# A change to a kernel

A Trainium2 kernel in raw Bass. Each change is traced through the code before it is run; then its result is given, and at the end why.

## The inputs

From the reference program:

~~~python
D_MODEL = 1024
BATCH = 1
SEQ = 512
DEPTH = 2
CHUNK = 64
Q_BLOCK = 128
N_MIXERS = 2
DIFF_HEADS = 8
DIFF_HEAD_DIM = D_MODEL // (2 * DIFF_HEADS)
SB_HEADS = 16
SB_HEAD_DIM = D_MODEL // SB_HEADS
N_GROUPS = 4
EXPERTS_PER_GROUP = 8
N_EXPERTS = N_GROUPS * EXPERTS_PER_GROUP
TOP_K = 2
EXPERT_HIDDEN = D_MODEL // 2
MOE_BLOCK = 128
RMS_EPS = 1e-6
SUBLN_EPS = 1e-5
MEM_LEN = 256
EPS = 1e-6
GLA_HEADS = 4
GLA_DV = 96
GLA_DK = 48
GLA_QK = GLA_HEADS * GLA_DK
GLA_WIDTH = GLA_HEADS * GLA_DV
GLA_GATE_RANK = 16
GLA_TAU = 16.0
GLA_CHUNK = 64
CONV_WIDTH = 256
CONV_K = 3
MLA_HEADS = 6
MLA_NOPE = 64
MLA_ROPE = 32
MLA_V = 64
MLA_Q_RANK = 256
MLA_KV_RANK = 256
MLA_WIDTH = MLA_HEADS * MLA_V
ROPE_BASE = 10000.0
D_MIX = GLA_WIDTH + CONV_WIDTH + MLA_WIDTH
MEM_HEADS = 4
MEM_HEAD_DIM = 128
MEM_INNER = MEM_HEADS * MEM_HEAD_DIM
IN_WIDTH = sum(IN_SPLITS)
_drawn_inputs = setup_inputs
def setup_inputs(seed=0):
    out = dict(first_inputs(seed))
    for name, value in second_inputs(seed + 1).items():
        if name != "x":
            out[name + "_2"] = value
    return out
def setup_inputs(seed=0):
    import zlib
    import numpy as np
    out = dict(_drawn_inputs(seed))
    spreads = {}
    factors = {'norm1_g': 3.373,
     'diff_lambda_k1': 8.0,
     'diff_lambda_q2': 8.0,
     'diff_subln_g': 3.934,
     'router_group_b': 5.185,
     'router_expert_b': 3.932,
     'gla_b_gate_2': 8.0,
     'gla_norm_2': 5.772,
     'mla_q_norm_2': 8.0,
     'mla_kv_norm_2': 8.0,
     'norm_xattn_2': 8.0,
     'norm_mem_2': 8.0,
     'norm_final_2': 2.826}
    for name, (base, spread) in spreads.items():
        noise = np.random.default_rng([zlib.crc32(name.encode()), seed]).standard_normal(out[name].shape)
        drawn = base * np.exp(spread * noise) if base else spread * noise
        out[name] = __import__('jax').numpy.asarray(drawn.astype(out[name].dtype))
    for name, factor in factors.items():
        out[name] = (out[name] * factor).astype(out[name].dtype)
    return out
~~~

## The kernel

This version passes the check below. Parts that the changes do not touch are left out, as marked.

~~~python
import math
from contextlib import ExitStack
import numpy as np
import concourse.bass as bass
from concourse import mybir
F32 = mybir.dt.float32
F32R = mybir.dt.float32r
I32 = mybir.dt.int32
ALU = mybir.AluOpType
ACT = mybir.ActivationFunctionType
AX = mybir.AxisListType.X
P = 128
D = 1024
S = 512
T = S // P
KD = D // P
DEPTH = 2
BANK = 512
BANKS = 8
SLOTS = 4
SLOT = 4096
# ... lines 22 to 24 left out
DIFF_LAMBDA_INIT = 0.8 - 0.6 * math.exp(0.0)
SB_HEADS = 16
HD = 64
# ... lines 28 to 38 left out
MEM = 256
MT = MEM // P
GH, GDK, GDV, CHUNK = 4, 48, 96, 64
GQK, GV = GH * GDK, GH * GDV
CW = 256
MH, NOPE, ROPE, MV = 6, 64, 32, 64
MQ = NOPE + ROPE
RANK = 256
XH, XD = 4, 128
# ... lines 48 to 91 left out
        self.kind, self.arg, self.fill, self.load, self.turn, self.residual = kind, arg, fill, load, turn, residual
        self.scaled, self.grouped, self.tiles_before = scaled, grouped, tiles_before
        self.updates = updates
def attention_steps(heads, ahead, per_head):
    steps = heads * T
    order = [(what, 0) for what in per_head]
    for s in range(steps + ahead + 1):
# ... lines 99 to 104 left out
        if s > ahead:
            order.append(("values", s - ahead - 1))
    return order
# ... lines 108 to 115 stand in the diff
    numbered = [what_s for what_s in diff_order() if what_s[0] != "mod_rest"]
    return {what_s: n for n, what_s in enumerate(numbered)}
def gla_fill(stage, what, h, part=0):
    first = stage.fill + 16
# ... lines 120 to 125 left out
_T0 = 6.28125
_T1 = float(np.float32(np.floor((2 * math.pi - _T0) * 2 ** 20) / 2 ** 20))
# ... lines 128 to 136 stand in the diff
        kinds += [("mod", layer), ("norm", ("first1", layer)), ("qkv", layer),
                  ("diff" if layer == 0 else "stick", layer)]
# ... lines 139 to 143 left out
    for layer in range(DEPTH):
        kinds += [("norm", ("mix", layer)), ("project", layer), ("latent_up", layer), ("latent", layer),
                  ("gla", layer), ("conv", layer), ("mtrans", layer), ("mix_out", layer),
                  ("norm", ("xattn", layer)), ("xq", layer), ("norm", ("mem", layer)), ("xkv", layer),
# ... lines 148 to 161 stand in the diff
    }
    plan, last_reader, fill, seen, residual, updates, scaled, grouped, tiles = [], [], 0, {}, None, 0, 0, 0, 0
    for kind, arg in kinds:
# ... lines 165 to 178 left out
        if kind in ("attn_out", "mix_out", "x_out"):
            residual = ("fills", fill)
        if kind in ("combine", "final"):
# ... lines 182 to 185 left out
def build_program(nc, x, c, norm1_g, norm2_g, ada_w, ada_b, diff_w_in, diff_w_out,
# ... lines 187 to 192 left out
    _, table_at = shape_constants()
    TABLE_WIDTH = tables.shape[1]
    plan, last_reader = plan_stages()
    ctx = ExitStack()
    with ctx:
        def sbuf(name, shape, dtype=F32):
            return ctx.enter_context(nc.sbuf_tensor(name, shape, dtype))
        def semaphore(name):
            return ctx.enter_context(nc.semaphore(name))
# ... lines 202 to 206 left out
        HT, HT_R = twofold("normed_by_feature", [P, KD, S])
        BIGA, BIGA_R = twofold("projections", [P, T * 3136])
        RING, RING_R = twofold("weight_ring", [P, SLOTS, SLOT])
        X = sbuf("residual", [P, T, D])
        GB = sbuf("gates", [P, 2, D])
        SCR, SCR_R = twofold("scratch", [P, 6144])
        CON = sbuf("constants", [P, TABLE_WIDTH])
        COLS = sbuf("columns", [P, 4, KD])
        GCOL = sbuf("gain_columns", [P, 10, KD])
        PS = ctx.enter_context(nc.psum_tensor("banks", [P, BANKS, BANK], F32))
# ... lines 217 to 224 left out
        ones = const("ones")
# ... lines 226 to 230 left out
        LAMV = sbuf("lambda_vectors", [P, 4, HD])
        LAM = sbuf("lambda", [P, 8])
        SUBG = sbuf("subln_gain", [P, 2])
        MODC = sbuf("modulation_columns", [P, 4, KD])
        CCOL = sbuf("condition", [P, 4, KD])
        RW = sbuf("router_weights", [P, KD, GROUPS + EXPERTS])
        RB = sbuf("router_bias", [P, GROUPS + EXPERTS])
        WTS = sbuf("expert_weights", [P, 2, T])
        TABI = sbuf("slot_table", [P, 2, TABLE], I32)
        CTRL = sbuf("block_experts", [1, MAX_BLOCKS + 8], I32)
# ... lines 241 to 251 stand in the diff
        at = table_at["alibi"][0]
# ... lines 253 to 259 stand in the diff
        slot_loaded = [semaphore(f"slot_loaded{n}") for n in range(SLOTS)]
        inputs_in = semaphore("inputs_in")
# ... lines 262 to 264 left out
        def full_wait(eng, n):
            eng.wait_ge(bank_full[n % BANKS], n // BANKS + 1)
        def drained_wait(eng, n):
            eng.wait_ge(bank_drained[n % BANKS], n // BANKS + 1)
        def free_wait(eng, n):
            if n >= BANKS:
                eng.wait_ge(bank_drained[n % BANKS], n // BANKS)
        def loaded_wait(eng, u):
            eng.wait_ge(slot_loaded[u % SLOTS], 16 * (u // SLOTS + 1))
        def bank(n):
            return PS[:, n % BANKS, :]
        def slot(u, width, k=KD):
            return RING[:, u % SLOTS, 0:k * width].rearrange("p (k n) -> p k n", k=k)
        def residual_wait(eng, stage, t=None):
# ... lines 279 to 282 left out
            if how == "updates":
                eng.wait_ge(residual_written, n - T + 1 + tiles[-1])
            else:
                for tile in tiles:
                    drained_wait(eng, n + 2 * tile)
                    drained_wait(eng, n + 2 * tile + 1)
        residual_written = semaphore("residual_written")
        act_prepared = semaphore("act_prepared")
        dve_prepared = semaphore("dve_prepared")
        sumsq_ready = semaphore("sumsq_ready")
        rstd_ready = semaphore("rstd_ready")
        xn_ready = semaphore("xn_ready")
# ... lines 295 to 304 stand in the diff
        group_normed = semaphore("group_normed")
        negmax_ready = semaphore("negmax_ready")
# ... lines 307 to 346 left out
        late_inputs_in = semaphore("late_inputs_in")
# ... lines 348 to 378 left out
        Y2 = BIGA[:, 0:8192].rearrange("p (j t n) -> p j t n", j=2, t=T)
        PART = SLOT // 2
        PART_AT = [RING[:, n // 2, PART * (n % 2):PART * (n % 2 + 1)] for n in range(2 * SLOTS)]
# ... lines 382 to 392 stand in the diff
        VM = SCR[:, 4608:6144].rearrange("p (t h n) -> p t h n", t=T, h=MH)
        XQT = BIGA[:, 0:2048].rearrange("p (h s) -> p h s", h=XH)
        XKT = BIGA[:, 2048:3072].rearrange("p (h s) -> p h s", h=XH)
# ... lines 396 to 426 left out
        def gate_piece(n):
# ... lines 428 to 430 left out
            first = (GV if j == 1 else 0) + half * width
# ... lines 432 to 462 left out
        def gains(stage):
            which, layer = stage.arg
# ... lines 465 to 470 left out
            return X, T, GCOL[:, {"mix": 4, "xattn": 6}[which] + layer, :], None
        def lane_columns(stage, k):
            if stage.arg[0] == "first2":
# ... lines 474 to 479 stand in the diff
        STICK_AT = [0, 512, 1024, 896]
        STICK_N = [S - P * kt for kt in range(T)]
# ... lines 482 to 484 left out
        def soft_plan(stage):
            if stage.kind == "latent":
                order = attention_steps(MH, AHEAD, ("turn_q", "turn_k"))
                return order, MH, float(MQ) ** -0.5, lambda i: P * (i + 1), MV, GV + CW
            order = attention_steps(XH, AHEAD, ())
            return order, XH, float(XD) ** -0.5, lambda i: MEM, XD, 0
        def by_row(w, n0, n1):
            return w[:, n0:n1].rearrange("(p k) n -> p k n", p=P)
        def by_chunk(w, n0, n1):
            return w[:, n0:n1].rearrange("(k p) n -> p k n", p=P)
        def weight_loads(stage):
            loads = whole_loads(stage)
# ... lines 497 to 505 stand in the diff
            if stage.kind == "attn_out":
                w = diff_w_out[0] if layer == 0 else sb_w_out[0]
                return [(BANK, KD, by_chunk(w, n * BANK, (n + 1) * BANK)) for n in range(2)]
# ... lines 509 to 528 left out
        def product_after(stage, steps=1):
            after = plan[plan.index(stage) + steps]
            return after if after.units else None
# ... lines 532 to 540 stand in the diff
            for n, v in enumerate((diff_lambda_q1, diff_lambda_k1, diff_lambda_q2, diff_lambda_k2)):
                late.append((LAMV[:, n, :], v[0].partition_broadcast(P)))
            for n, g in enumerate((norm1_g, norm2_g, norm_mix_2, norm_xattn_2, norm_mem_2)):
                for layer in range(DEPTH):
                    if n == 1:
                        late.append((GCOL[:, 2 * n + layer, :].rearrange("p (h k) -> p h k", h=2), g[layer].rearrange("(h p k) -> p h k", h=2, p=P)))
                    else:
                        late.append((GCOL[:, 2 * n + layer, :], g[layer].rearrange("(p k) -> p k", p=P)))
            assert (len(first), len(late)) == (N_FIRST, N_LATE)
            for dst, src in first:
# ... lines 551 to 568 stand in the diff
                    by_lane = RW.rearrange("p (h k) n -> p h k n", h=2)
# ... lines 570 to 574 left out
                    sp.dma_start(RB[:, 0:GROUPS], router_group_b[layer].partition_broadcast(P)).then_inc(router_in, 16)
                    sp.dma_start(RB[:, GROUPS:], router_expert_b[layer].rearrange("g e -> (g e)").partition_broadcast(P)).then_inc(router_in, 16)
                if stage.kind == "final":
                    residual_wait(sp, stage)
                    g = final_norm_g if stage.arg == 0 else norm_final_2
                    sp.dma_start(GB[:, 0, :], g.partition_broadcast(P)).then_inc(gain_in, 16)
# ... lines 581 to 585 left out
                if stage.kind == "project":
# ... lines 587 to 590 left out
                    sp.dma_start(GN[:, :], gla_norm_2[layer].partition_broadcast(P)).then_inc(mixer_in, 16)
                    sp.dma_start(CWT[:, :, :], conv_w_2[layer].partition_broadcast(P)).then_inc(mixer_in, 16)
                    sp.dma_start(RG[:, 0, :], mla_q_norm_2[layer].rearrange("(p k) -> p k", p=P)).then_inc(mixer_in, 16)
                    sp.dma_start(RG[:, 1, :], mla_kv_norm_2[layer].rearrange("(p k) -> p k", p=P)).then_inc(mixer_in, 16)
                for n, load in enumerate(weight_loads(stage)):
# ... lines 596 to 599 left out
                    if u == SLOTS:
# ... lines 601 to 613 stand in the diff
                if stage.kind == "experts":
# ... lines 615 to 644 left out
        def _(pe):
            def fill_done(last, n):
                last.then_inc(bank_full[n % BANKS], 1)
            pe.wait_ge(inputs_in, 16 * N_FIRST)
            for stage in plan:
# ... lines 650 to 670 stand in the diff
                        n = f0 + k
                        free_wait(pe, n)
# ... lines 673 to 677 left out
                def unit_ready(i):
                    loaded_wait(pe, u0 + 2 * i + 1)
# ... lines 680 to 694 left out
                if stage.kind == "qkv":
                    for j in range(24):
                        if j % 4 == 0:
                            w_high, w_low = unit_ready(j // 4)
                        cols = slice((j % 4) * P, (j % 4 + 1) * P)
# ... lines 700 to 705 left out
                if stage.kind in ("xq", "xkv"):
                    norm_fill = f0 - KD
                    if stage.kind == "xq":
                        cols, v_tiles = S, 0
                    else:
                        cols, v_tiles = MEM, MT
# ... lines 712 to 721 left out
                    for t in range(v_tiles):
                        n = f0 + XH + t
                        if t == 0:
                            loaded_wait(pe, u0 + 1)
                            w = slot(u0 + 1, BANK)
                        free_wait(pe, n)
# ... lines 728 to 730 left out
                if stage.kind == "diff":
                    for n in range(f0 - BANKS, f0):
                        drained_wait(pe, n)
# ... lines 734 to 745 stand in the diff
                        n = made[what, s]
                        h, i = divmod(s, T)
                        rows = slice(i * P, (i + 1) * P)
                        free_wait(pe, n)
# ... lines 750 to 756 left out
                        if what == "values":
                            drained_wait(pe, made["turned", s])
# ... lines 759 to 814 left out
                if stage.kind in ("attn_out", "mix_out") and stage.units:
                    units = [unit_ready(0)]
                    for t in range(T):
                        cols = slice(t * P, (t + 1) * P)
# ... lines 819 to 935 left out
                if stage.kind in ("latent", "xattn"):
# ... lines 937 to 942 left out
                    made = {what_s: n for n, what_s in enumerate(order, f0)}
# ... lines 944 to 970 left out
                if stage.kind == "gla":
# ... lines 972 to 1004 left out
                    def outputs(h, n):
# ... lines 1006 to 1008 left out
                        for t in range(T):
                            cols = slice(t * GDV, (t + 1) * GDV)
# ... lines 1011 to 1017 left out
                    for h in range(GH):
# ... lines 1019 to 1030 left out
                        for t in range(T):
                            cols = slice(t * P, (t + 1) * P)
# ... lines 1033 to 1051 left out
        def _(act):
            own = [0]
            def settle(instruction):
                own[0] += 1
                instruction.then_inc(act_done, 1)
                act.wait_ge(act_done, own[0])
            def drained(instruction, n):
                instruction.then_inc(bank_drained[n % BANKS], 1)
            def unit_high(stage, i):
                if i == stage.units:
# ... lines 1062 to 1080 stand in the diff
                    src, tiles = (X, T) if stage.kind == "final" else gains(stage)[0:2]
                    if src is not X:
                        act.wait_ge(late_inputs_in, 16 * (N_LATE + stage.arg[1] + 1))
# ... lines 1084 to 1089 left out
                if stage.kind == "norm":
                    _, tiles, gain, shift = gains(stage)
                    if stage.arg[0] == "first2":
                        for t in range(T):
                            act.wait_ge(xn_ready, stage.tiles_before + t + 1)
# ... lines 1095 to 1100 stand in the diff
                            full_wait(act, n)
                            bias = 0.0 if shift is None else shift[:, k:k + 1]
                            drained(act.activation(HT[:, k, 0:tiles * P], bank(n)[:, 0:tiles * P], ACT.Identity, bias=bias, scale=gain[:, k:k + 1]), n)
                        if product_after(stage):
                            drained_wait(act, n)
                            act.copy(HT_HIGH[:, k, :], HT[:, k, :]).then_inc(chunk_high, 1)
# ... lines 1107 to 1120 left out
                if stage.kind == "diff":
                    made = {what_s: f0 + n for what_s, n in diff_fills().items()}
# ... lines 1123 to 1227 left out
                if stage.kind in ("latent", "xattn"):
                    order, heads, scale, span, dv, _ = soft_plan(stage)
                    made = {what_s: n for n, what_s in enumerate(order, f0)}
# ... lines 1231 to 1296 left out
        def _(pool):
            own = [0]
            def settle(instruction):
                own[0] += 1
                instruction.then_inc(pool_done, 1)
                pool.wait_ge(pool_done, own[0])
# ... lines 1303 to 1305 left out
            def silu_piece(stage, n):
                j, t, cols, gate, room = gate_piece(n)
# ... lines 1308 to 1314 left out
            def past_only(buf, done):
                for at in STICK_AT:
# ... lines 1317 to 1332 stand in the diff
                if stage.kind == "latent_up":
                    pool.wait_ge(squares_ready, squares_before(stage) + 1)
# ... lines 1335 to 1399 left out
        def _(dve):
            own = [0]
            def settle(instruction):
                own[0] += 1
                instruction.then_inc(dve_done, 1)
                dve.wait_ge(dve_done, own[0])
            def drained(instruction, n):
                instruction.then_inc(bank_drained[n % BANKS], 1)
            def unit_low_half(stage, i):
# ... lines 1409 to 1411 left out
                loaded_wait(dve, u + 1)
                dve.tensor_tensor(rounded_slot(u, width), slot(u, width), rounded_slot(u + 1, width).bitcast(F32), ALU.subtract).then_inc(unit_low, 1)
            def chunk_low_half(product, k):
                dve.wait_ge(chunk_high, product.splits_before + k + 1)
                dve.tensor_tensor(HT_LOW[:, k, :], HT[:, k, :], HT_HIGH[:, k, :].bitcast(F32), ALU.subtract).then_inc(chunk_low, 1)
            dve.wait_ge(inputs_in, 16 * N_FIRST)
            dve.wait_ge(act_prepared, 1)
# ... lines 1419 to 1465 stand in the diff
                        src_ap, dst = bank(n)[:, 0:tiles * P], HT[:, k, 0:tiles * P]
                        if shift is None:
                            drained(dve.tensor_scalar(dst, src_ap, gain[:, k:k + 1], None, ALU.mult), n)
                        else:
                            drained(dve.tensor_scalar(dst, src_ap, gain[:, k:k + 1], shift[:, k:k + 1], ALU.mult, ALU.add), n)
# ... lines 1471 to 1478 left out
                if stage.kind == "qkv":
# ... lines 1480 to 1487 left out
                    for j in range(1, 8, 2):
                        n = f0 + 16 + j
                        full_wait(dve, n)
                        drained(dve.tensor_copy(V[:, j % T, (j // T) * BANK:(j // T + 1) * BANK], bank(n)), n)
# ... lines 1492 to 1506 stand in the diff
                            if r >= 3:
                                full_wait(dve, made["turned", r - 3])
                            for m in range(2):
                                n = made[f"map{m}", r]
                                full_wait(dve, n)
                                drained(dve.scalar_tensor_tensor(SA(r)[:, m, 0:L], const("alibi")[:, S - L:S], slope, bank(n)[:, 0:L], ALU.mult, ALU.add), n)
                            for m in range(2):
                                drained_wait(dve, made[f"map{m}", r])
                            dve.tensor_reduce(MX[:, r % 3, :], SA(r)[:, :, 0:L], AX, ALU.max, negate=True).then_inc(negmax_ready, 1)
                        s = r - 1
                        if s >= 0:
                            L = P * (s % T + 1)
                            dve.wait_ge(diff_exp, 2 * (s + 1))
                            settle(dve.reciprocal(RCP[:, s % 3, :], SUM[:, s % 3, :]))
                            settle(dve.tensor_tensor(RCP[:, s % 3, 1:2], RCP[:, s % 3, 1:2], LAM[:, 5:6], ALU.mult))
# ... lines 1522 to 1529 stand in the diff
                        if g >= 2:
# ... lines 1531 to 1556 left out
                if stage.kind in ("otrans", "mtrans", "xtrans"):
                    for c in range(1, XH if stage.kind == "xtrans" else KD, 2):
                        n = f0 + c
                        full_wait(dve, n)
                        if stage.kind == "otrans":
                            drained(dve.tensor_scalar(HT[:, c, :], bank(n), SUBG[:, 1:2], None, ALU.mult), n)
                        else:
                            drained(dve.tensor_copy(HT[:, c, :], bank(n)), n)
                        if product_after(stage):
                            chunk_low_half(product_after(stage), c - 1)
                            chunk_low_half(product_after(stage), c)
# ... lines 1568 to 1575 stand in the diff
                            cols = slice(half * BANK, (half + 1) * BANK)
                            full_wait(dve, n)
                            if stage.kind == "attn_out":
                                gated_y = SCR[:, 5120 + half * BANK:5120 + (half + 1) * BANK]
                                settle(dve.tensor_tensor(gated_y, bank(n), GB[:, 0, cols], ALU.mult))
                                drained(dve.tensor_tensor(X[:, t, cols], X[:, t, cols], gated_y, ALU.add), n)
                            else:
                                drained(dve.tensor_tensor(X[:, t, cols], X[:, t, cols], bank(n), ALU.add), n)
# ... lines 1584 to 1635 left out
                    settle(dve.tensor_tensor(RT("first"), RT("upto"), RT("nblocks"), ALU.subtract))
                    settle(dve.scalar_tensor_tensor(RT("first"), RT("first"), EXPERTS - 1.0, const("iota")[:, 0:EXPERTS], ALU.add, ALU.subtract))
# ... lines 1638 to 1675 left out
                if stage.kind == "experts":
                    s = blocks[layer]
                    gain, shift = COLS[:, 3, :], COLS[:, 2, :]
                    turned = PS[:, 0, :].rearrange("p (j h s) -> p j h s", j=4, h=2)
# ... lines 1680 to 1915 left out
~~~

## The check

Each version is built for the chip and then run in the instruction-level simulator with its race detector on. The run must end, and the outputs must be finite and agree with the reference within bounds. A version can fail by a data race, a semaphore race, a deadlock, NaN or inf, wrong values, a read of memory that it has not written, or a refusal by the build. The simulator fills memory that was never written with NaN and refuses most reads of bytes that still belong to an earlier tile.

## Change 1, to the kernel above

~~~diff
--- before.py
+++ after.py
@@ -108,8 +108,8 @@
 def diff_order():
     order = []
     for what, s in attention_steps(DIFF_HEADS, AHEAD, ()):
-        if what == "turned" and s < 2 * MOD_CHUNKS:
-            order += [("mod_rest" if s % 2 else "mod", s // 2)]
+        if what == "turned" and s % MOD_EVERY in (MOD_FROM, MOD_FROM + 1) and s // MOD_EVERY < MOD_GROUPS - 1:
+            order += [("mod" if s % MOD_EVERY == MOD_FROM else "mod_rest", s // MOD_EVERY + 1)]
         order += [("map0", s), ("map1", s)] if what == "scores" else [(what, s)]
     return order
 def diff_fills():
@@ -128,9 +128,12 @@
 TURN = (_T0, _T1, 2 * math.pi - _T0 - _T1)
 PI_BELOW = 3.1415925
 AHEAD = 2
-MOD_CHUNKS = 6 * D // BANK
+MOD_CHUNKS = 4
+MOD_GROUPS = DEPTH * 6 * D // (MOD_CHUNKS * BANK)
+MOD_EVERY = 6
+MOD_FROM = 4
 N_FIRST = 3
-N_LATE = 3 + 4 + 10
+N_LATE = 2 + 4 + 10
 def plan_stages():
     kinds = []
     for layer in range(DEPTH):
@@ -148,14 +151,14 @@
                   ("xattn", layer), ("xtrans", layer), ("x_out", layer)]
     kinds += [("final", 1)]
     fills = {
-        "mod": 13, "norm": KD, "qkv": 24, "diff": len(diff_fills()), "stick": 0, "otrans": KD,
+        "mod": 1, "norm": KD, "qkv": 24, "diff": len(diff_fills()), "stick": 0, "otrans": KD,
         "attn_out": 8, "route": 3, "experts": 0, "combine": 0, "final": 0,
         "project": len(IN_CHUNKS) * T, "latent_up": 4 + 4 * T, "latent": MH * (2 + 3 * T),
         "gla": 8 + GH * 6, "conv": 2, "mtrans": KD, "mix_out": 8,
         "xq": XH, "xkv": XH + MT, "xattn": 3 * XH * T, "xtrans": XH, "x_out": 8,
     }
     readers = {
-        "mod": list(range(MOD_CHUNKS)), "diff": [diff_fills()["mod", j] for j in range(MOD_CHUNKS)], "attn_out": [6, 7],
+        "diff": [diff_fills()["mod", g] for g in range(1, MOD_GROUPS) for _ in range(MOD_CHUNKS)], "attn_out": [6, 7],
         "qkv": [T * j + T - 1 for j in range(3 * D // BANK)],
         "project": [T * j + T - 1 for j in range(len(IN_CHUNKS))], "latent_up": [3 + 2 * T, 3 + 4 * T],
         "mix_out": [6, 7], "xq": [XH - 1], "xkv": [XH - 1, XH + MT - 1], "x_out": [7],
@@ -241,11 +244,11 @@
         ROWS_IN = sbuf("block_rows_in", [P, 1], I32)
         TICK = sbuf("carrier", [P, 1], I32)
         ROWS_OUT = sbuf("block_rows_out", [P, 1], I32)
-        COS = sbuf("rope_cos", [P, T, ROPE // 2])
-        SIN = sbuf("rope_sin", [P, T, ROPE // 2])
+        ROPES = sbuf("rope_tables", [P, 5, T, ROPE // 2])
+        COS, SIN, ANGLE = ROPES[:, 0], ROPES[:, 1], ROPES[:, 2:5]
+        CB = ROPES.rearrange("p a t n -> p (a t n)")[:, 0:KD * 32].rearrange("p (k n) -> p k n", k=KD)
         POSI = sbuf("positions", [P, T], I32)
         POSF = sbuf("positions_float", [P, T])
-        ANGLE = sbuf("rope_steps", [P, 3, T, ROPE // 2])
         SIN_T = [ANGLE[:, n] for n in range(3)]
         GW = LAMV[0:32].rearrange("p a n -> p (a n)")[:, 0:GQK]
         GN = RW[:, :, :].rearrange("p k n -> p (k n)")[:, 0:GDV]
@@ -253,7 +256,7 @@
         CWT = CON[:, at:at + 3 * CW].rearrange("p (j n) -> p j n", j=3)
         RG = sbuf("rank_gains", [P, 2, 2])
         xn_d = nc.dram_tensor("xn_rows", [S, D], F32, kind="Internal").ap()
-        mod_d = nc.dram_tensor("second_modulation", [1, 6 * D], F32, kind="Internal").ap()
+        mod_d = nc.dram_tensor("modulation", [DEPTH, 6 * D], F32, kind="Internal").ap()
         y_d = nc.dram_tensor("y_rows", [2 * S, D], F32, kind="Internal").ap()
         bank_full = [semaphore(f"bank_full{n}") for n in range(BANKS)]
         bank_drained = [semaphore(f"bank_drained{n}") for n in range(BANKS)]
@@ -295,10 +298,10 @@
         chunk_high = semaphore("chunk_high")
         chunk_low = semaphore("chunk_low")
         unit_low = semaphore("unit_low")
+        first_ada_in = semaphore("first_ada_in")
         bias_row_in = [semaphore(f"bias_row_in{n}") for n in range(2)]
         mod_stored = [semaphore(f"mod_stored{n}") for n in range(2)]
-        mod_columns_in = semaphore("mod_columns_in")
-        mod_gates_in = semaphore("mod_gates_in")
+        modulation_in = semaphore("modulation_in")
         squares_ready = semaphore("squares_ready")
         group_sums = semaphore("group_sums")
         group_rstd = semaphore("group_rstd")
@@ -382,11 +385,9 @@
         PART_AT += [buf.rearrange("p a n -> p (a n)")[:, PART * n:PART * (n + 1)] for buf in (HT, XN) for n in range(2)]
         xn_halves = xn_d.rearrange("s (h n) -> (s h) n", h=2)
         y_halves = y_d.rearrange("s (h n) -> (s h) n", h=2)
-        MODROW = HT[0:1, :, :].rearrange("p (q a) n -> p q (a n)", a=2)
-        ADAB = BIGA[0:1, 6144:12288]
-        MOD_ROW = [SCR[0:1, 4096 + BANK * n:4096 + BANK * (n + 1)] for n in range(2)]
-        BIAS_ROW = [SCR[0:1, 5120 + BANK * n:5120 + BANK * (n + 1)] for n in range(2)]
-        CB = BIGA[:, 0:1024].rearrange("p (k n) -> p k n", k=KD)
+        MOD_ROW = [SCR[:, 4096 + BANK * n:4096 + BANK * (n + 1)] for n in range(2)]
+        BIAS_ROW = [SCR[:, 5120 + BANK * n:5120 + BANK * (n + 1)] for n in range(2)]
+        FIRST_ADA = [buf[:, n:n + SLOT].rearrange("p (k n) -> p k n", k=KD) for buf, n in ((BIGA, 0), (BIGA, SLOT), (BIGA, 2 * SLOT), (SCR, 0))]
         MEMT = BIGA[:, 4096:6144].rearrange("p (t n) -> p t n", t=MT)
         QM = SCR[:, 0:2304].rearrange("p (t h n) -> p t h n", t=T, h=MH)
         KM = SCR[:, 2304:4608].rearrange("p (t h n) -> p t h n", t=T, h=MH)
@@ -474,6 +475,10 @@
                 h, j = divmod(k, KD // 2)
                 return slice(BANK * h + j, BANK * (h + 1), KD // 2)
             return slice(k, D, KD)
+        def mod_group(g):
+            return g // 3, slice(g % 3 * MOD_CHUNKS * BANK, (g % 3 + 1) * MOD_CHUNKS * BANK)
+        def group_stored(eng, g):
+            eng.wait_ge(mod_stored[g % 2], 16 * (g // 2 + 1))
         def stick_view(g):
             b = 3 * (g % 2)
             return PS[:, b:b + 3, :].rearrange("p b n -> p (b n)")
@@ -497,9 +502,9 @@
             return [load for unit in loads for load in (unit, None)] if stage.units else loads
         def whole_loads(stage):
             layer = stage.arg
-            if (stage.kind, layer) == ("mod", 0) or stage.kind == "diff":
-                w = ada_w[1 if stage.kind == "diff" else 0]
-                return [(BANK, KD, by_row(w, n * BANK, (n + 1) * BANK)) for n in range(MOD_CHUNKS)]
+            if stage.kind == "diff":
+                return [(BANK, KD, by_row(ada_w[mod_group(g)[0]], n, n + BANK)) for g in range(1, MOD_GROUPS)
+                        for n in range(mod_group(g)[1].start, mod_group(g)[1].stop, BANK)]
             if stage.kind == "qkv":
                 w = diff_w_in[0] if layer == 0 else sb_w_in[0]
                 return [(BANK, KD, by_row(w, n * BANK, (n + 1) * BANK)) for n in range(6)]
@@ -532,9 +537,12 @@
         block = ctx.enter_context(nc.Block())
         @block.sync
         def _(sp):
-            first = [(CCOL[:, 0, :], c[0].rearrange("(p k) -> p k", p=P)), (ADAB, ada_b[0:1, :]), (CON[:, :], tables)]
+            def bias_rows(g):
+                layer, cols = mod_group(g)
+                for j, n in enumerate(range(cols.start, cols.stop, BANK)):
+                    sp.dma_start(BIAS_ROW[g % 2][32 * j:32 * (j + 1), :], ada_b[layer, n:n + BANK].partition_broadcast(32)).then_inc(bias_row_in[g % 2], 16)
+            first = [(CCOL[:, 0, :], c[0].rearrange("(p k) -> p k", p=P)), (X[:, :, :], x[0].rearrange("(t p) n -> p t n", p=P)), (CON[:, :], tables)]
             late = [
-                (X[:, :, :], x[0].rearrange("(t p) n -> p t n", p=P)),
                 (SUBG[:, 0:1], diff_subln_g[0].rearrange("(p k) -> p k", p=P)),
                 (POSI[:, :], positions_2[0].rearrange("(t p) -> p t", p=P)),
             ]
@@ -551,18 +559,26 @@
                 sp.dma_start(dst, src).then_inc(inputs_in, 16)
             for stage in plan:
                 layer = stage.arg
+                def modulation_columns(layer, quarters):
+                    for q, part in quarters:
+                        columns, row = MODC[:, q, :], mod_d[layer, part * D:(part + 1) * D]
+                        if q < 2:
+                            sp.dma_start(columns, row.rearrange("(p k) -> p k", p=P)).then_inc(modulation_in, 16)
+                        else:
+                            sp.dma_start(columns.rearrange("p (h k) -> p h k", h=2), row.rearrange("(h p k) -> p h k", h=2, p=P)).then_inc(modulation_in, 16)
+                def modulation_gates(layer):
+                    for which, part in enumerate((2, 5)):
+                        sp.dma_start(GB[:, which, :], mod_d[layer, part * D:(part + 1) * D].partition_broadcast(P)).then_inc(modulation_in, 16)
+                if stage.kind == "mod" and layer == 0:
+                    for n in range(MOD_CHUNKS):
+                        sp.dma_start(FIRST_ADA[n], by_row(ada_w[0], n * BANK, (n + 1) * BANK)).then_inc(first_ada_in, 16)
+                    bias_rows(0)
                 if stage.kind == "mod" and layer == 1:
-                    for stored_rows in mod_stored:
-                        sp.wait_ge(stored_rows, 16 * MOD_CHUNKS // 2)
-                    for q, part in enumerate((0, 1, 3, 4)):
-                        columns, row = MODC[:, q, :], mod_d[0, part * D:(part + 1) * D]
-                        if q < 2:
-                            sp.dma_start(columns, row.rearrange("(p k) -> p k", p=P)).then_inc(mod_columns_in, 16)
-                        else:
-                            sp.dma_start(columns.rearrange("p (h k) -> p h k", h=2), row.rearrange("(h p k) -> p h k", h=2, p=P)).then_inc(mod_columns_in, 16)
+                    for g in range(3, MOD_GROUPS):
+                        group_stored(sp, g)
+                    modulation_columns(1, ((0, 0), (1, 1), (2, 3), (3, 4)))
                     residual_wait(sp, stage)
-                    for which, part in enumerate((2, 5)):
-                        sp.dma_start(GB[:, which, :], mod_d[0, part * D:(part + 1) * D].partition_broadcast(P)).then_inc(mod_gates_in, 16)
+                    modulation_gates(1)
                 if stage.kind == "attn_out":
                     if layer:
                         drained_wait(sp, plan[[p.kind for p in plan].index("route")].fill)
@@ -601,13 +617,23 @@
                         with nc.allow_non_contiguous_dma(reason="a few positions"):
                             for late_dst, late_src in late:
                                 sp.dma_start(late_dst, late_src).then_inc(late_inputs_in, 16)
-                    if stage.kind == "diff":
-                        if n >= 2:
-                            drained_wait(sp, stage.fill + diff_fills()["mod", n - 2])
-                        sp.dma_start(BIAS_ROW[n % 2], ada_b[1:2, n * BANK:(n + 1) * BANK]).then_inc(bias_row_in[n % 2], 16)
+                        group_stored(sp, 0)
+                        modulation_columns(0, ((0, 0), (1, 1)))
+                    if stage.kind == "diff" and n % MOD_CHUNKS == 0:
+                        g = n // MOD_CHUNKS + 1
+                        if g == 2:
+                            drained_wait(sp, plan[0].fill)
+                        if g > 2:
+                            drained_wait(sp, stage.fill + diff_fills()["mod", g - 2])
+                        bias_rows(g)
                     if u >= SLOTS:
                         full_wait(sp, last_reader[u - SLOTS])
                     sp.dma_start(slot(u, width, k), src).then_inc(slot_loaded[u % SLOTS], 16)
+                if stage.kind == "diff":
+                    for g in (1, 2):
+                        group_stored(sp, g)
+                    modulation_columns(0, ((2, 3), (3, 4)))
+                    modulation_gates(0)
                 if stage.kind == "xq":
                     sp.wait_ge(mixed, 3 * (stage.turn + 1))
                     sp.dma_start(MEMT, mem_2[0].rearrange("(t p) n -> p t n", p=P)).then_inc(late_inputs_in, 16)
@@ -650,21 +676,12 @@
                 f0, u0, layer = stage.fill, stage.load, stage.arg
                 if stage.kind == "mod" and layer == 0:
                     pe.wait_ge(dve_prepared, 1)
-                    for n in range(12):
-                        free_wait(pe, f0 + n)
-                        loaded_wait(pe, u0 + n)
-                        w = slot(u0 + n, BANK)
-                        for k in range(KD):
-                            pe.matmul(bank(f0 + n), CB[:, k, :], w[:, k, :], start=k == 0, stop=False)
-                        fill_done(pe.matmul(bank(f0 + n), ones[0:1, :], ADAB[:, n * BANK:(n + 1) * BANK], start=False, stop=True), f0 + n)
-                    fc = f0 + 12
-                    free_wait(pe, fc)
-                    for q, part in enumerate((0, 1, 3, 4)):
-                        drained_wait(pe, f0 + 2 * part)
-                        drained_wait(pe, f0 + 2 * part + 1)
-                        for k in range(KD):
-                            last = pe.matmul(bank(fc)[:, q * KD + k:q * KD + k + 1], MODROW[0:1, q, slice(k, D, KD) if q < 2 else slice(BANK * (k // 4) + k % 4, BANK * (k // 4 + 1), 4)], ones[0:1, 0:1], start=True, stop=True)
-                    fill_done(last, fc)
+                    free_wait(pe, f0)
+                    pe.wait_ge(first_ada_in, 16 * MOD_CHUNKS)
+                    for k in range(KD):
+                        for n in range(MOD_CHUNKS):
+                            last = pe.matmul(bank(f0)[32 * n:32 * (n + 1), :], CB[:, k, :], FIRST_ADA[n][:, k, :], start=k == 0, stop=k == KD - 1, skip_group_check=True)
+                    fill_done(last, f0)
                 if stage.kind == "norm":
                     _, tiles, _, _ = gains(stage)
                     for k in range(KD):
@@ -734,12 +751,15 @@
                     made = {what_s: f0 + n for what_s, n in diff_fills().items()}
                     for what, s in diff_order():
                         if what in ("mod", "mod_rest"):
-                            n, u = made["mod", s], u0 + s
+                            n, u = made["mod", s], u0 + MOD_CHUNKS * (s - 1)
                             if what == "mod":
                                 free_wait(pe, n)
-                                loaded_wait(pe, u)
+                                for m in range(MOD_CHUNKS):
+                                    loaded_wait(pe, u + m)
                             for k in range(0, KD // 2) if what == "mod" else range(KD // 2, KD):
-                                last = pe.matmul(bank(n)[0:1, :], CCOL[:, 2, k:k + 1], slot(u, BANK)[:, k, :], start=k == 0, stop=k == KD - 1)
+                                for m in range(MOD_CHUNKS):
+                                    last = pe.matmul(bank(n)[32 * m:32 * (m + 1), :], CB[:, k, :], slot(u + m, BANK)[:, k, :], start=k == 0, stop=k == KD - 1,
+                                                     skip_group_check=True)
                             if what == "mod_rest":
                                 fill_done(last, n)
                             continue
@@ -1062,19 +1082,14 @@
                     return
                 u, width = stage.load + 2 * i, unit_width(stage, i)
                 loaded_wait(act, u)
-                full_wait(act, last_reader[u + 1 - SLOTS])
+                if u + 1 >= SLOTS:
+                    full_wait(act, last_reader[u + 1 - SLOTS])
                 act.copy(rounded_slot(u + 1, width), slot(u, width)).then_inc(slot_loaded[(u + 1) % SLOTS], 16)
             act.wait_ge(inputs_in, 16 * N_FIRST)
             act.activation(CCOL[:, 1, :], CCOL[:, 0, :], ACT.Exp, scale=-1.0).then_inc(act_prepared, 1)
             for stage in plan:
                 f0, layer = stage.fill, stage.arg
-                if stage.kind == "mod" and layer == 0:
-                    for q, part in enumerate((0, 1, 3, 4)):
-                        for half in range(2):
-                            n = f0 + 2 * part + half
-                            full_wait(act, n)
-                            drained(act.copy(MODROW[:, q, half * BANK:(half + 1) * BANK], bank(n)[0:1, :]), n)
-                    act.wait_ge(late_inputs_in, 16 * N_LATE)
+                if stage.kind == "qkv" and layer == 0:
                     act.wait_ge(dve_prepared, 2)
                     act.activation(LAM[:, 2:4], LAM[:, 0:2], ACT.Exp).then_inc(act_prepared, 1)
                 if stage.kind in ("norm", "final"):
@@ -1095,6 +1110,8 @@
                             act.dma_start(xn_d[t * P:(t + 1) * P, :], XN[:, t, :]).then_inc(xn_stored, 16)
                     if product_after(stage):
                         unit_high(product_after(stage), 0)
+                    if stage.arg == ("first1", 0):
+                        act.wait_ge(dve_prepared, 3)
                     for k in range(KD):
                         n = f0 + k
                         if k % 2 == 0:
@@ -1317,16 +1334,22 @@
                     diagonal = buf[:, at:at + P]
                     last = pool.affine_select(out=diagonal, in_=diagonal, compare_op=ALU.is_gt, fill=0.0, base=0, pattern=[[1, P]], channel_multiplier=-1)
                 last.then_inc(done, 1)
+            def store_group(g):
+                layer, cols = mod_group(g)
+                pool.dma_start(mod_d[layer, cols].rearrange("(j n) -> j n", j=MOD_CHUNKS), MOD_ROW[g % 2][0:P:32, :]).then_inc(mod_stored[g % 2], 16)
             pool.wait_ge(inputs_in, 16 * N_FIRST)
             for stage in plan:
                 layer = stage.arg
                 if stage.kind in ("norm", "final"):
                     pool.wait_ge(sumsq_ready, stage.scaled + 1)
                     rstd(T if stage.kind == "final" else gains(stage)[1], D, 1e-6, rstd_ready)
+                if stage.kind == "norm" and stage.arg == ("first1", 0):
+                    drained_wait(pool, plan[0].fill)
+                    store_group(0)
                 if stage.kind == "diff":
-                    for j in range(MOD_CHUNKS):
-                        drained_wait(pool, stage.fill + diff_fills()["mod", j])
-                        pool.dma_start(mod_d[0:1, j * BANK:(j + 1) * BANK], MOD_ROW[j % 2]).then_inc(mod_stored[j % 2], 16)
+                    for g in range(1, MOD_GROUPS):
+                        drained_wait(pool, stage.fill + diff_fills()["mod", g])
+                        store_group(g)
                 if stage.kind == "otrans":
                     pool.wait_ge(group_sums, 1)
                     rstd(T * DIFF_HEADS, P, 1e-5, group_rstd)
@@ -1419,47 +1442,41 @@
             settle(dve.tensor_scalar_add(CCOL[:, 2, :], CCOL[:, 1, :], 1.0))
             settle(dve.reciprocal(CCOL[:, 3, :], CCOL[:, 2, :]))
             settle(dve.tensor_tensor(CCOL[:, 2, :], CCOL[:, 3, :], CCOL[:, 0, :], ALU.mult))
-            dve.tensor_copy(CB, CCOL[:, 2, :].unsqueeze(2).to_broadcast([P, KD, P])).then_inc(dve_prepared, 1)
-            dve.wait_ge(late_inputs_in, 16 * N_LATE)
-            settle(dve.tensor_tensor(LAMV[:, 0, :], LAMV[:, 0, :], LAMV[:, 1, :], ALU.mult))
-            settle(dve.tensor_tensor(LAMV[:, 2, :], LAMV[:, 2, :], LAMV[:, 3, :], ALU.mult))
-            dve.reduce_sum(LAM[:, 0:1], LAMV[:, 0, :], AX)
-            dve.reduce_sum(LAM[:, 1:2], LAMV[:, 2, :], AX).then_inc(dve_prepared, 1)
-            settle(dve.tensor_scalar(SUBG[:, 1:2], SUBG[:, 0:1], 1.0 - DIFF_LAMBDA_INIT, None, ALU.mult))
+            dve.tensor_copy(CB, CCOL[:, 2, :].unsqueeze(2).to_broadcast([P, KD, 32])).then_inc(dve_prepared, 1)
             for stage in plan:
                 f0, layer = stage.fill, stage.arg
-                if stage.kind == "mod" and layer == 0:
-                    for which, part in enumerate((2, 5)):
-                        for half in range(2):
-                            n = f0 + 2 * part + half
-                            full_wait(dve, n)
-                            drained(dve.tensor_copy(GB[:, which, half * BANK:(half + 1) * BANK], bank(n)), n)
-                    dve.wait_ge(act_prepared, 2)
-                    settle(dve.tensor_tensor(LAM[:, 4:5], LAM[:, 3:4], LAM[:, 2:3], ALU.subtract))
-                    settle(dve.tensor_scalar_add(LAM[:, 5:6], LAM[:, 4:5], -DIFF_LAMBDA_INIT))
-                    full_wait(dve, f0 + 12)
-                if stage.kind == "mod":
-                    cols = bank(f0 + 12)[:, 0:4 * KD].rearrange("p (q k) -> p q k", q=4)
-                    if layer == 1:
-                        dve.wait_ge(mod_columns_in, 64)
-                        cols = MODC
-                    dve.tensor_copy(COLS[:, 0, :], cols[:, 0, :])
-                    dve.tensor_copy(COLS[:, 2, :], cols[:, 2, :])
-                    dve.scalar_tensor_tensor(COLS[:, 1, :], cols[:, 1, :], 1.0, GCOL[:, layer, :], ALU.add, ALU.mult)
-                    last = dve.scalar_tensor_tensor(COLS[:, 3, :], cols[:, 3, :], 1.0, GCOL[:, 2 + layer, :], ALU.add, ALU.mult)
-                    if layer == 0:
-                        drained(last, f0 + 12)
-                        drained_wait(dve, f0 + 12)
-                    else:
-                        settle(last)
+                def shift_and_gain(layer, q):
+                    dve.tensor_copy(COLS[:, q, :], MODC[:, q, :])
+                    return dve.scalar_tensor_tensor(COLS[:, q + 1, :], MODC[:, q + 1, :], 1.0, GCOL[:, q + layer, :], ALU.add, ALU.mult)
+                if stage.kind == "mod" and layer == 1:
+                    dve.wait_ge(modulation_in, 160)
+                    shift_and_gain(1, 0)
+                    settle(shift_and_gain(1, 2))
+                if stage.kind == "norm" and stage.arg == ("first2", 0):
+                    dve.wait_ge(modulation_in, 64)
+                    settle(shift_and_gain(0, 2))
                 if stage.kind == "norm":
                     src, tiles, gain, shift = gains(stage)
                     dve.wait_ge(rstd_ready, stage.scaled + 1)
                     for t in range(tiles):
                         dve.tensor_scalar(XN[:, t, :], src[:, t, :], RSTD[:, t:t + 1], None, ALU.mult).then_inc(xn_ready, 1)
                     product = product_after(stage)
+                    if stage.arg == ("first1", 0):
+                        full_wait(dve, plan[0].fill)
+                        dve.wait_ge(bias_row_in[0], 16 * MOD_CHUNKS)
+                        drained(dve.tensor_tensor(MOD_ROW[0], bank(plan[0].fill), BIAS_ROW[0], ALU.add), plan[0].fill)
+                        dve.wait_ge(late_inputs_in, 16 * N_LATE)
+                        settle(dve.tensor_tensor(LAMV[:, 0, :], LAMV[:, 0, :], LAMV[:, 1, :], ALU.mult))
+                        settle(dve.tensor_tensor(LAMV[:, 2, :], LAMV[:, 2, :], LAMV[:, 3, :], ALU.mult))
+                        dve.reduce_sum(LAM[:, 0:1], LAMV[:, 0, :], AX)
+                        dve.reduce_sum(LAM[:, 1:2], LAMV[:, 2, :], AX).then_inc(dve_prepared, 1)
+                        settle(dve.tensor_scalar(SUBG[:, 1:2], SUBG[:, 0:1], 1.0 - DIFF_LAMBDA_INIT, None, ALU.mult))
                     if product:
                         unit_low_half(product, 0)
+                    if stage.arg == ("first1", 0):
+                        dve.wait_ge(modulation_in, 32)
+                        shift_and_gain(0, 0).then_inc(dve_prepared, 1)
+                        dve.wait_ge(dve_prepared, 3)
                     for k in range(1, KD, 2):
                         n = f0 + k
                         full_wait(dve, n)
@@ -1492,15 +1509,19 @@
                 if stage.kind == "diff":
                     made = {what_s: f0 + n for what_s, n in diff_fills().items()}
                     steps = DIFF_HEADS * T
+                    dve.wait_ge(act_prepared, 2)
+                    settle(dve.tensor_tensor(LAM[:, 4:5], LAM[:, 3:4], LAM[:, 2:3], ALU.subtract))
+                    settle(dve.tensor_scalar_add(LAM[:, 5:6], LAM[:, 4:5], -DIFF_LAMBDA_INIT))
                     for r in range(steps + 1):
-                        j = (r - AHEAD - 2) // 2
-                        if r % 2 == 0 and 0 <= j < MOD_CHUNKS:
-                            n = made["mod", j]
+                        g, at_step = divmod(r - AHEAD - 2 - MOD_FROM, MOD_EVERY)
+                        g += 1
+                        if at_step == 0 and 1 <= g < MOD_GROUPS:
+                            n = made["mod", g]
                             full_wait(dve, n)
-                            dve.wait_ge(bias_row_in[j % 2], 16 * (j // 2 + 1))
-                            if j >= 2:
-                                dve.wait_ge(mod_stored[j % 2], 16 * (j // 2))
-                            drained(dve.tensor_tensor(MOD_ROW[j % 2], bank(n)[0:1, :], BIAS_ROW[j % 2], ALU.add), n)
+                            dve.wait_ge(bias_row_in[g % 2], 16 * MOD_CHUNKS * (g // 2 + 1))
+                            if g >= 2:
+                                group_stored(dve, g - 2)
+                            drained(dve.tensor_tensor(MOD_ROW[g % 2], bank(n), BIAS_ROW[g % 2], ALU.add), n)
                         if r < steps:
                             h, i = divmod(r, T)
                             L, slope = P * (i + 1), 2.0 ** (-8.0 * (h + 1) / DIFF_HEADS)
@@ -1522,8 +1543,8 @@
                             settle(dve.tensor_scalar(SA(s)[:, 0, 0:L], SA(s)[:, 0, 0:L], RCP[:, s % 3, 0:1], None, ALU.mult))
                             dve.scalar_tensor_tensor(SA(s)[:, 0, 0:L], SA(s)[:, 1, 0:L], RCP[:, s % 3, 1:2], SA(s)[:, 0, 0:L], ALU.mult, ALU.add).then_inc(diff_ready, 1)
                 if stage.kind == "otrans":
-                    for stored_rows in mod_stored:
-                        dve.wait_ge(stored_rows, 16 * MOD_CHUNKS // 2)
+                    for g in range(MOD_GROUPS - 2, MOD_GROUPS):
+                        group_stored(dve, g)
                 if stage.kind == "stick":
                     def clamp(g):
                         dve.wait_ge(z_full, g + 1)
@@ -1568,8 +1589,8 @@
                     if product_after(stage):
                         unit_low_half(product_after(stage), 1)
                 if stage.kind in ("attn_out", "mix_out", "x_out"):
-                    if stage.kind == "attn_out" and layer == 1:
-                        dve.wait_ge(mod_gates_in, 32)
+                    if stage.kind == "attn_out":
+                        dve.wait_ge(modulation_in, 96 * (layer + 1))
                     for t in range(T):
                         for half in range(2):
                             n = f0 + 2 * t + half
~~~

### Trace

1. Hunks in order.
- `diff_order`: mod work goes at s%6 in (4,5), keyed by group.
- Constants: MOD_CHUNKS=4, MOD_GROUPS=2·6·1024/2048=6, N_LATE=16.
- `fills`/`readers`: mod has 1 fill and no ring units; diff has 20 units.
- Rope buffers merge into ROPES, and CB moves there.
- `mod_d` becomes [2, 6144].
- Semaphores: `first_ada_in` is new; `modulation_in` replaces `mod_columns_in` and `mod_gates_in`.
- MOD_ROW and BIAS_ROW become 128 partitions; FIRST_ADA lies in BIGA and SCR.
- `mod_group` and `group_stored` are added; diff loads are regrouped.
- SP: X joins `first`; bias, column and gate DMAs are rearranged.
- PE: four 32-row products share a bank, in mod and in diff.
- ACT: guarded `last_reader`, moved waits, `dve_prepared` 3.
- Pool: `store_group`.
- DVE: modulation moves into norm, diff, otrans and attn_out.

2. Order and counts. s = 4,5 gives g=1; 10,11 g=2; 16,17 g=3; 22,23 g=4; 28,29 g=5; s//6 < 5 keeps all five. DVE uses `divmod(r - 8, 6)`: r=8 gives g=1, r=20 g=3, r=32 g=5, and `range(steps + 1)` reaches 32. The readers list has 5·4=20 entries for 20 loads. `late` holds 2+4+10=16, and `first` still holds 3. The counts agree.

3. Buffers. Each FIRST_ADA piece is 8·512=4096 columns: BIGA 0..12287 of 12544, SCR 0..4095. MOD_ROW is SCR 4096..5119 and BIAS_ROW 5120..6143, so they are disjoint. CB needs 256 of ROPES' 5·4·16=320 columns and overlies COS, SIN and two angle rows. It must live until the g=5 product; the rope writes are in lines left out, as is the norm's square scratch. No verdict can rest on either.

4. Are the packed products legal? CB[:, k, :] is 128x32, and outputs start at partitions 0, 32, 64, 96. The Trainium skill's PSUM page puts the region cleared by a first matmul at bank × written quadrants. So four `start=k == 0` groups in different quadrants of one bank do not clear each other. All 128 rows are written before `bank(n)` is read. DVE takes one PSUM and one SBUF input into SBUF, which is legal.

5. Does the start deadlock? PE waits `dve_prepared` 1 (CB copied) and `first_ada_in` 64; four DMAs give 64. DVE writes XN, waits fill 0 and bias 64, writes MOD_ROW[0] and drains, and only then waits for the late inputs. SP issues those at u=4, in qkv, before `full_wait` on unit 0. Pool then stores group 0, SP passes `group_stored(sp, 0)`, and issues two column DMAs. ACT has already made unit 0's high half: u+1=1 is below SLOTS, so the guard skips a bogus reader. DVE meets `modulation_in` 32 and raises `dve_prepared` to 3 for ACT. No cycle appears in these lines.

6. Group semaphores. Bias: g=0 brings sem 0 to 64; g=1 sem 1 to 64; g=2 sem 0 to 128, issued only after `drained_wait(sp, plan[0].fill)`; g=5 sem 1 to 192. The wait is `16 * MOD_CHUNKS * (g // 2 + 1)`: 64, 128, 128, 192, 192 for g=1..5. Reuse is held by a drain of g-2, so no later increment can meet an earlier wait. Stores: g=2 on sem 0 follows DVE's `group_stored(dve, g - 2)`, so value 16 means group 0 alone. The last, g=4 and 5, reach 48 each, as otrans waits. These stay exact.

7. Bank pressure in diff. Mod g=1 takes fill n at turned 4; then come turned 4, values 3, two maps of 7, turned 5, values 4, map0 of 8, and map1 of 8 as fill n+8. DVE at r=8 drains n before it looks for the maps of 8, so fill n+8 is freed. Ring units 12..15 serve g=1, and 16..19 wait for its fill through `last_reader`. PE needs only the four slots of a group at once. No stall follows.

8. Column contents. Parts 0 and 1 are columns 0..2047, which is group 0; parts 2..5 are groups 1 and 2, both waited after the diff loads; layer 1 is groups 3..5, waited at mod 1. The layer-1 rewrite of MODC comes after SP's expert stage. The later expert loads need routing computed after `first2`, though the deciding lines are left out.

9. `modulation_in`, layer 0. Two columns reach 32; DVE's `wait_ge(modulation_in, 32)` can be met by these only, since the next DMAs need group 1, which DVE makes later. After diff come two columns and two gates, 64 more: total 96. Could the `first2` wait for 64 be met by gates with a column missing? Attn_out earlier waits `96 * (layer + 1)` = 96, which needs all six DMAs, so DVE holds everything before it asks for 64.

10. `modulation_in`, layer 1. SP issues `modulation_columns(1, ...)`, four DMAs, 96 to 160. Then `residual_wait(sp, stage)` and `modulation_gates(1)`, two more, to 192. DVE waits `dve.wait_ge(modulation_in, 160)`. Can gates count toward this 160? The residual wait concerns layer 0's combine updates. Those precede DVE's mod 1 block and say nothing about that DVE wait or the column DMAs' landing. SP waits for no column DMA between the two calls. So gates may be in flight with columns: three columns (48) and one gate (16) give 160 with a column outstanding.

11. Does queue order rescue it? The Trainium skill's DMA page says completion is not FIFO per issuing engine, and warns that two DMAs in flight sharing one semaphore can satisfy a wait before the earlier data landed. The removed code had `mod_columns_in` at 64 and `mod_gates_in` at 32, so gates could not meet the column wait. Here the attn_out wait for 192 is exact, but comes after `shift_and_gain(1, 0)` has read MODC.

12. Weighing. Groups, banks, counts and startup close on printed lines. Residual doubts are the hidden rope writes over CB and hidden SCR use in the norm. The one traced fault is the wait for 160, which column or gate increments can meet in different mixes; this is a semaphore race even when columns usually land early, with a stale MODC read behind it. The forecast is a failure by semaphore race at the second layer's modulation.

Verdict before the run: it fails with a semaphore race (chance of passing: 24 in 100).

### Result

The version failed with a semaphore race.

~~~text
SemaphoreRace: SP (I-315) increments semaphore 138:modulation_in from 160 to 176 and is not ordered after DVE (I-11677)'s wait for it >= 160, which can be met by SP (I-310) (incremented it to 112), SP (I-311) (incremented it to 128), SP (I-312) (incremented it to 144), SP (I-313) (incremented it to 160) and also by SP (I-311) (incremented it to 128), SP (I-312) (incremented it to 144), SP (I-313) (incremented it to 160) and this update: on hardware the wait may pass after either.
~~~

## Trying a fix

Step 10 found this fault: SP I-315 is a DMA of `modulation_gates(1)`, whose increment to 176 can help meet DVE I-11677's wait for 160, meant for the columns I-310 to I-313. SP must order the gates after the columns have landed.

~~~diff
--- before.py
+++ after.py
@@ -579,4 +579,5 @@
                     modulation_columns(1, ((0, 0), (1, 1), (2, 3), (3, 4)))
                     residual_wait(sp, stage)
+                    sp.wait_ge(modulation_in, 160)
                     modulation_gates(1)
                 if stage.kind == "attn_out":
~~~

SP now issues both gate DMAs only after the increments up to 160, so their updates are ordered after everything DVE's wait counts. The column DMAs do not need the gates, so the new wait closes no cycle, and the total of 192 for attn_out stays. Layer 0 asks for 96 before 64 and needs no change. The remaining risk is a later fault that this stop hid, such as one in the shared rope buffer. Chance of passing: 87 in 100.

The patched version passed the check.

The patched version passed, which bears out the cause; it was not run on a chip. The patch cures the fault: both gate DMAs start only after all four column increments. It gives up the overlap of the second layer's gate DMAs with its column DMAs, and SP's later DMAs queue behind the new wait. The merged semaphore stays. The order that the try said SP must make was not the only cure: a semaphore for the gates alone, as before the change, with the counts of the waits changed to match, would also keep their increments out of DVE's wait for the columns.

## Why change 1 failed

An increment that a wait for at least a count did not count is safe when it is ordered after the wait, or after the increments that the wait counted. The gate increments had neither order. The message gives the two mixes, and the Trainium skill's DMA page gives the chip's side, as step 11 says. Before the change, `mod_columns_in` and `mod_gates_in` kept the two sets apart.

A chip could be harmed: `shift_and_gain` could read a MODC quarter not yet landed (not run).

The trace in hindsight. The forecast was right. Step 10 decided it, and step 11 supplied the chip rule. Step 9's order of the waits for 96 and 64 also holds, so the patched version needed no second wait for layer 0; that the first layer's attn_out comes before `first2` is in left-out lines of `plan_stages`, and the pass agrees with it.

Step 7 rested partly on left-out lines, since six lines of the body of `attention_steps` are not printed, and neither are the lines of `plan_stages` that set each stage's `load` and double the entries of `last_reader`, on which units 12 to 15 depend. Step 8's remark on expert loads did too, as it says.

The open doubts, rope writes over CB and hidden uses of SCR, stand unchanged in the patched version, which passed, so the check finds no fault there. The trace named no second fault.

To carry over. When a change merges the completion semaphores of several DMA sets, check for each wait below the final total whether a later set's increments can help reach its value before the wait has passed and while an earlier DMA that it is meant to count is still in flight.
